# A change to a kernel

A Trainium2 kernel in Tile. Each change is traced through the code before it is run; then its result is given, and at the end why.

## The inputs

From the reference program:

~~~python
D_MODEL = 2048
BATCH = 1
SEQ = 512
DEPTH = 1
NSA_WIDTH = D_MODEL // 2
GLA_WIDTH = D_MODEL - NSA_WIDTH
MIX_WIDTH = NSA_WIDTH + GLA_WIDTH
NSA_HEAD_DIM = 64
NSA_HEADS = NSA_WIDTH // NSA_HEAD_DIM
NSA_KV_HEADS = 4
NSA_Q_PER_KV = NSA_HEADS // NSA_KV_HEADS
CMP_BLOCK = 32
CMP_STRIDE = 16
SEL_BLOCK = 64
N_SEL = 16
WINDOW = 512
N_BRANCH = 3
GLA_HEADS = 4
GLA_DV = GLA_WIDTH // GLA_HEADS
GLA_DK = GLA_DV // 2
GLA_GATE_RANK = 16
GLA_GATE_NORM = 16.0
GLA_CHUNK = 64
N_GROUPS = 4
EXPERTS_PER_GROUP = 8
N_EXPERTS = N_GROUPS * EXPERTS_PER_GROUP
TOP_K = 2
EXPERT_FF = D_MODEL // 4
MOE_BLOCK = 128
EPS = 1e-6
NEG = -1e30
FORCE = 1e30
IN_SPLITS = (NSA_HEADS * NSA_HEAD_DIM,
             2 * N_BRANCH * NSA_KV_HEADS * NSA_HEAD_DIM,
             N_BRANCH * NSA_HEADS,
             GLA_HEADS * GLA_DK,
             GLA_HEADS * GLA_DK,
             GLA_HEADS * GLA_DV,
             GLA_HEADS * GLA_DV,
             GLA_GATE_RANK)
~~~

The reference program's inputs, by name, type and shape:

~~~text
x: float32 [1, 512, 2048]
c: float32 [1, 2048]
w_ada: float32 [1, 2048, 12288]
b_ada: float32 [1, 12288]
norm1_w: float32 [1, 2048]
w_in: float32 [1, 2048, 5696]
cmp_pos_k: float32 [1, 32, 64]
cmp_w1_k: float32 [1, 2048, 64]
cmp_w2_k: float32 [1, 64, 64]
cmp_pos_v: float32 [1, 32, 64]
cmp_w1_v: float32 [1, 2048, 64]
cmp_w2_v: float32 [1, 64, 64]
gla_w_gate2: float32 [1, 16, 512]
gla_b_gate: float32 [1, 512]
gla_norm_w: float32 [1, 256]
w_out: float32 [1, 2048, 2048]
norm2_w: float32 [1, 2048]
w_router_group: float32 [1, 2048, 4]
b_router_group: float32 [1, 4]
w_router_expert: float32 [1, 2048, 32]
b_router_expert: float32 [1, 32]
w_expert_gate: float32 [1, 32, 2048, 512]
w_expert_up: float32 [1, 32, 2048, 512]
w_expert_down: float32 [1, 32, 512, 2048]
norm_f_w: float32 [2048]
~~~

## The kernel

This version passes the check below. Parts that the changes do not touch are left out, as marked.

~~~python
from contextlib import ExitStack
import concourse.bass as bass
import concourse.tile as tile
from concourse import mybir
from concourse.bass import ds
from concourse._compat import with_exitstack
F32 = mybir.dt.float32
F32R = mybir.dt.float32r
BF = mybir.dt.bfloat16
I32 = mybir.dt.int32
U8 = mybir.dt.uint8
AF = mybir.ActivationFunctionType
OP = mybir.AluOpType
AX = mybir.AxisListType
PSUM = bass.MemoryType.PSUM
DRAM = bass.MemoryType.DRAM
S = 512
D = 2048
NT = S // 128
KT = D // 128
EPS = 1e-6
FAR = -1e33
BIG = 3e38
NE = 32
FF = 512
CAPS = (32, 64)
NSMALL = 16
WARM = 6
O_Q, O_KC, O_VC, O_KS, O_VS, O_KW, O_VW = 0, 1024, 1280, 1536, 1792, 2048, 2304
O_GATE, O_GQ, O_GK, O_GV, O_OG, O_LR = 2560, 2608, 3120, 3632, 4656, 5680
@with_exitstack
def block_kernel(ctx, tc, a, out, dbg=None, stop=None):
    nc = tc.nc
    dbg = dbg or {}
    def dump(name, ap):
        if name in dbg:
            nc.sync.dma_start(dbg[name], ap)
# ... lines 38 to 41 left out
    consts = ctx.enter_context(tc.tile_pool(name="consts", bufs=1))
    big = ctx.enter_context(tc.tile_pool(name="big", bufs=1))
    ring = ctx.enter_context(tc.tile_pool(name="ring", bufs=4))
    dram = ctx.enter_context(tc.tile_pool(name="dram", bufs=1, space=DRAM))
    def raw_tile(shape):
        return ring.tile(shape, F32, name="raw")
    ident = consts.tile([128, 128], F32, name="ident")
    ones = consts.tile([128, 128], F32, name="ones")
    mhalf = consts.tile([128, 8], F32, name="mhalf")
    colv = consts.tile([128, 70], F32, name="colv")
    bada = consts.tile([128, 96], F32, name="bada")
    modc = consts.tile([128, 6, KT], F32, name="modc")
    csil = consts.tile([128, KT], F32, name="csil")
    s1 = consts.tile([128, KT], F32, name="s1")
    w2c = consts.tile([128, KT], F32, name="w2c")
    colp = consts.tile([128, 4, 12], F32, name="colp")
    modp = consts.tile([128, 2, 4, 4], F32, name="modp")
    w2p = consts.tile([128, 4, 4], F32, name="w2p")
# ... lines 60 to 62 left out
    nc.gpsimd.affine_select(ident, ident, pattern=[[1, 128]], compare_op=OP.not_equal,
                            fill=1.0, base=0, channel_multiplier=-1)
    def rsqrt_small(dst, src, shape, mul):
        p, f = shape
        nc.vector.tensor_scalar(dst, src, mul, EPS, op0=OP.mult, op1=OP.add)
        nc.gpsimd.tensor_tensor(dst, dst, mhalf[:p, :f], OP.pow)
    def two_parts(name, shape):
        return [[big.tile([128, *shape], F32R, name=f"{name}{w}{n}", tag=f"{w}{n}") for n in range(4)]
                for w in ("hi", "lo")]
    hthi, htlo = two_parts("ht", (4, S))
    P1 = ExitStack()
    psA = P1.enter_context(tc.tile_pool(name="psA", bufs=1, space=PSUM))
    def pj():
        return psA.tile([128, 512], F32, name="pj", bufs=2)
    def sc():
        return psA.tile([128, 512], F32, name="sc", bufs=3)
    def pt():
        return psA.tile([128, 512], F32, name="pt", bufs=2)
    def pv():
        return psA.tile([128, 512], F32, name="pv", bufs=1)
    wsp = P1.enter_context(tc.tile_pool(name="wsp", bufs=4))
    PA = ExitStack()
    accp = PA.enter_context(tc.tile_pool(name="accp", bufs=5))
    st = ExitStack()
    stp = st.enter_context(tc.tile_pool(name="stp", bufs=1))
    xnT = stp.tile([128, KT, S], F32, name="xnT")
    vrow = stp.tile([70, 128], F32, name="vrow")
    brow = stp.tile([96, 128], F32, name="brow")
# ... lines 91 to 97 left out
    prow4 = stp.tile([12, 512], F32, name="prow4")
    nc.scalar.dma_start(prow4[0:8], a["b_ada"][0, 3 * D:5 * D].rearrange("(a b) -> a b", b=512))
    nc.scalar.dma_start(prow4[8:12], a["norm2_w"][0].rearrange("(a b) -> a b", b=512))
    ps = pt()
    nc.tensor.transpose(ps[:, 0:70], vrow, ident[:70, :70])
    nc.vector.tensor_copy(colv, ps[:, 0:70])
    ps = pt()
    nc.tensor.transpose(ps[:, 0:96], brow, ident[:96, :96])
    nc.vector.tensor_copy(bada, ps[:, 0:96])
    ps = pt()
# ... lines 108 to 111 left out
    def ada_macs(q, k0, nk, ps=None):
        w = 128 * nk
        nr = 16 // nk
        acc = accp.tile([128, 512], F32, name="acc")[:, 0:w]
        c0 = q * D + 128 * k0
# ... lines 117 to 134 left out
    def ada_sums(q, accs):
        ps = pt()
        for c in range(4):
            nc.tensor.matmul(ps[32 * c:32 * c + 32], ones[:, 0:32], accs[c], start=True, stop=True)
        row = accp.tile([128, 512], F32, name="acc")
# ... lines 140 to 153 left out
    def ada_two(k0, nk):
        cols = slice(k0, k0 + nk)
        for q in (1, 0):
# ... lines 157 to 159 left out
            row = accp.tile([128, 512], F32, name="acc")[:, 0:128 * nk]
# ... lines 161 to 168 left out
    def ada_steps(q):
        accs = []
        for cc in range(4):
            accs.append((yield from ada_macs(q, 4 * cc, 4)))
        ada_sums(q, accs)
        if q == 4:
            nc.vector.scalar_tensor_tensor(w2c, modc[:, 4, :], 1.0, colv[:, 32:48], op0=OP.add, op1=OP.mult)
            nc.vector.scalar_tensor_tensor(w2p.rearrange("p n j -> p j n"), modp[:, 1].rearrange("p n j -> p j n"), 1.0,
                                           colp[:, :, 8:12], op0=OP.add, op1=OP.mult)
    def run(gen):
        while True:
            try:
                next(gen)
            except StopIteration as e:
                return e.value
    ss1 = stp.tile([128, NT], F32, name="ss1")
    r1 = stp.tile([128, NT], F32, name="r1")
    xts = []
    for i in range(NT):
        xt = raw_tile([128, D])
        nc.sync.dma_start(xt, x[i * 128:(i + 1) * 128, :])
        xts.append(xt)
    for i in range(NT):
        sq = stp.tile([128, D], F32, name="sq")
        nc.scalar.activation(sq, xts[i], AF.Square, accum_out=ss1[:, i:i + 1])
        rsqrt_small(r1[:, i:i + 1], ss1[:, i:i + 1], (128, 1), 1.0 / D)
        dg = stp.tile([128, 128], F32, name="dg", bufs=2)
# ... lines 196 to 204 left out
    def proj_load(parts):
        raw = raw_tile([128, KT, 128])
        n = 0
        for c0, m in parts:
            nc.sync.dma_start(raw[:, :, n:n + m], w_in[:, c0:c0 + m].rearrange("(k p) c -> p k c", p=128))
            n += m
        return raw
    first = [pj(), pj(), sc(), sc(), sc(), pv()]
    chunks = [(0, 4), (4, 4), (8, 4), (12, 4)]
    run(ada_two(*chunks[0]))
    for ci, (k0, nk) in enumerate(chunks):
        k1 = k0 + nk
        steps = 2 * chunks[ci + 1][1] if k1 < KT else 0
        nxt = ada_two(*chunks[ci + 1]) if steps else iter(())
        nc.vector.scalar_tensor_tensor(s1[:, k0:k1], modc[:, 1, k0:k1], 1.0, colv[:, 16 + k0:16 + k1],
                                       op0=OP.add, op1=OP.mult)
        rkv = stp.tile([128, 4, 512], F32, name="rkv", bufs=2)
        nc.sync.dma_start(rkv[:, 0:nk], w_in[128 * k0:128 * k1, O_KC:O_KC + 512].rearrange("(k p) c -> p k c", p=128))
        rks = stp.tile([128, 4, 256], F32, name="rks", bufs=2)
        for b0, c0 in ((0, O_KS), (128, O_VS)):
# ... lines 225 to 231 left out
        for bi in range(6):
            src = rkv[:, 0:nk, 128 * bi:128 * bi + 128] if bi < 4 else \
                rks[:, 0:nk, 128 * (bi - 4):128 * (bi - 4) + 128]
            hi = wsp.tile([128, 4, 128], F32R, name="whi")
            lo = wsp.tile([128, 4, 128], F32R, name="wlo")
# ... lines 237 to 245 left out
        for _ in nxt:
# ... lines 247 to 257 left out
    def ada_some(n):
        ada_owed[0] += n
        while ada_owed[0] >= 1:
            ada_owed[0] -= 1
            next(ada_rest, None)
    PW = ExitStack()
    wk = PW.enter_context(tc.tile_pool(name="wk", bufs=1))
    def proj(parts, raw=None):
        raw = raw or proj_load(parts)
        n = sum(m for _, m in parts)
        ps = pj()
        for p in range(4):
            hi = wsp.tile([128, 4, 128], F32R, name="whi")
            lo = wsp.tile([128, 4, 128], F32R, name="wlo")
# ... lines 272 to 281 left out
    mixd = dram.tile([KT, 128, S], F32, name="mixd")
    base = wk.tile([128, 512], F32, name="base")
# ... lines 284 to 287 left out
    cdist = wk.tile([128, NT, 32], F32, name="cdist")
# ... lines 289 to 294 left out
    rowok = wk.tile([128, 1], F32, name="rowok")
# ... lines 296 to 298 left out
    kcbd = [wk.tile([128, 64], F32, name=f"kcbd{g}") for g in range(4)]
    vcbd = [wk.tile([128, 128], F32, name=f"vcbd{g}") for g in range(4)]
# ... lines 301 to 303 left out
    def compress_shift(banks):
        a2s = []
        for pair in range(2):
            ps = banks[pair]
            for hf in range(2):
                a2 = wk.tile([128, 528], F32, name="a2", tag="s", bufs=4)
# ... lines 310 to 317 left out
    def compress_in(a2s, w1, w2, pos):
        w1t = []
        for hh in range(2):
            t = wk.tile([128, 8, 64], F32, name="cw1", tag="PT", bufs=4)
            nc.scalar.dma_start(t, w1[1024 * hh:1024 * hh + 1024].rearrange("(j p) c -> p j c", p=128))
            w1t.append(t)
        w2t = wk.tile([64, 64], F32, name="cw2", tag="cw2", bufs=2)
        nc.scalar.dma_start(w2t, w2)
        prow = wk.tile([16, 128], F32, name="cpr", tag="cpr")
        nc.scalar.dma_start(prow, pos.rearrange("(j two) d -> j (two d)", two=2))
        ps = pt()
        nc.tensor.transpose(ps[:, 0:16], prow, ident[:16, :16])
        pcol = wk.tile([128, 16], F32, name="cpc", tag="cpc", bufs=2)
        nc.vector.tensor_copy(pcol, ps[:, 0:16])
        blk = raw_tile([128, 16, 4, 32])
# ... lines 333 to 341 left out
    def compress(which, blk, w1t, w2t):
        ps = pt()
        for j in range(16):
            nc.tensor.matmul(ps[0:64, 0:128], w1t[j // 8][:, j % 8], blk[:, j], start=(j == 0), stop=(j == 15))
        u = wk.tile([64, 128], F32, name="cu", tag="pc", bufs=2)
        t = wk.tile([64, 128], F32, name="ct", tag="pc", bufs=2)
# ... lines 348 to 351 left out
        nc.scalar.activation(t, t, AF.Tanh, scale=0.7978845608028654)
        nc.vector.tensor_scalar(t, t, 1.0, 0.5, op0=OP.add, op1=OP.mult)
        nc.vector.tensor_mul(u, u, t)
        ps = pt()
# ... lines 356 to 373 left out
    glr = wk.tile([128, 512], F32, name="glr")
    nc.gpsimd.memset(glr, 0.0)
    sg = wk.tile([128, NT, 48], F32, name="sg")
    wg2 = wk.tile([128, 512], F32, name="wg2")
# ... lines 378 to 380 left out
    ps = pt()
# ... lines 382 to 386 left out
    ptc = wk.tile([128, 512], F32, name="ptc")
    nc.gpsimd.memset(ptc, 0.0)
    def k_split(ps):
        his, los = [], []
        for hf in range(2):
            h = slice(64 * hf, 64 * hf + 64)
            o = slice(64 - 64 * hf, 128 - 64 * hf)
            hi = wk.tile([128, 512], F32R, name="khi", tag="k", bufs=8)
            lo = wk.tile([128, 512], F32R, name="klo", tag="k", bufs=8)
# ... lines 396 to 402 left out
    def v_tok(ps):
        vt = wk.tile([128, 512], F32, name="vt", tag="vt", bufs=1)
        nc.scalar.copy(vt, ps)
        p2 = pt()
        for i in range(NT):
            nc.tensor.transpose(p2[:, i * 128:(i + 1) * 128], vt[:, i * 128:(i + 1) * 128], ident)
        v = wk.tile([128, NT, 128], F32, name="v", tag="v", bufs=4)
        nc.scalar.copy(v, p2.rearrange("p (i c) -> p i c", i=NT))
        return v
# ... lines 412 to 424 left out
    for pair in range(2):
        if pair:
            K = [k_split(proj([(o + 128, 128)])) for o in (O_KS, O_KW)]
            V = [v_tok(proj([(o + 128, 128)])) for o in (O_VS, O_VW)]
        else:
            K, V = [KS0, KW0], [VS0, VW0]
        for j in range(4 * pair, 4 * pair + 4):
# ... lines 432 to 434 left out
            qn = wk.tile([128, 512], F32, name="qn", tag="qn", bufs=1)
            nc.scalar.activation(qn, ps, AF.Copy, scale=0.125)
            qh = [wk.tile([128, 512], F32R, name=f"q2{r}", tag="q2", bufs=6) for r in range(2)]
            ql = wk.tile([128, 512], F32R, name="ql", tag="s", bufs=4)
# ... lines 439 to 444 left out
            for r in range(2):
                s_ = wk.tile([128, 512], F32, name="strip", tag="strip", bufs=2)
                nc.vector.tensor_scalar(s_, base, slope[2 * j + r], None, op0=OP.mult)
                strips.append(s_)
            cst = wk.tile([128, NT, 2, 32], F32, name="cst", tag="cst", bufs=1)
# ... lines 450 to 455 left out
            pc = wk.tile([128, 8, 32], F32, name="pc", tag="pc", bufs=2)
            sm = wk.tile([128, 16], F32, name="csm", tag="csm", bufs=2)
# ... lines 458 to 476 left out
            for i in range(NT):
                W = 128 * (i + 1)
                WN = max(W, 256)
                for br in range(2):
                    mx = wk.tile([128, 8], F32, name="mx", tag="mx", bufs=4)
                    ss = []
                    for r in range(2):
# ... lines 484 to 488 left out
                        s_ = wk.tile([128, 512], F32, name="s", tag="s", bufs=4)
# ... lines 490 to 502 left out
                    for r in range(2):
# ... lines 504 to 511 left out
                        p_ = wk.tile([128, 512], F32, name="PT", tag="PT", bufs=4)
# ... lines 513 to 521 left out
            mo = wk.tile([128, 512], F32, name="mo", tag="s", bufs=4)
# ... lines 523 to 530 left out
    jm = wk.tile([128, 32], F32, name="jm")
    im = wk.tile([128, 32], F32, name="im")
    pcol = wk.tile([128, 1], I32, name="pcol")
    irow = wk.tile([128, 32], I32, name="irow")
# ... lines 535 to 537 left out
    jrow = wk.tile([128, 32], I32, name="jrow")
    xrow = wk.tile([128, 32], I32, name="xrow")
    nc.vector.tensor_tensor(jrow, pcol.to_broadcast([128, 32]), irow, OP.bitwise_xor)
    masks = {}
    for m in (16, 8, 4, 2, 1, 0):
        mk = wk.tile([128, 32], F32, name=f"mk{m}")
# ... lines 544 to 554 left out
        mu = wk.tile([128, 32], U8, name=f"mu{m}")
        nc.vector.tensor_copy(mu, mk)
        masks[m] = mu
    def gt(name, tag="k", bufs=8, shape=(128, 512)):
        return wk.tile(list(shape), F32, name=name, tag=tag, bufs=bufs)
    def mix_load(q):
        nk = 4 if q < 3 else 2
        mr = raw_tile([128, 4, S])
        nc.sync.dma_start(mr[:, 0:nk], mixd[4 * q:4 * q + nk].rearrange("k p t -> p k t"))
        return q, mr, nk
    def wo_load(n, q):
        wt = raw_tile([128, 4, 512])
        nc.sync.dma_start(wt, w_out[512 * q:512 * q + 512, 512 * n:512 * n + 512].rearrange("(k p) c -> p k c", p=128))
        return wt
    for h in range(4):
        ps = pt()
# ... lines 571 to 573 left out
        nc.scalar.activation(z, ps, AF.Identity, bias=colv[:, 66 + h:67 + h])
        nc.scalar.activation(e, z, AF.Abs)
        nc.scalar.activation(e, e, AF.Exp, scale=-1.0)
        nc.scalar.activation(e, e, AF.Ln, bias=1.0)
# ... lines 578 to 584 left out
        ps = proj([(O_GQ + 128 * h, 128)])
        gq = gt("gq", "q2", 6)
        nc.scalar.activation(gq, ps, AF.Copy, scale=128.0 ** -0.5)
        ps = proj([(O_GK + 128 * h, 128)])
        gk = gt("gk", "q2", 6)
        nc.scalar.copy(gk, ps)
        AT = gt("at", "PT", 4, (128, NT, 128))
# ... lines 592 to 640 left out
        nc.scalar.activation(eb, b, AF.Exp, scale=0.0625)
# ... lines 642 to 647 left out
        nc.scalar.activation(kx, kx, AF.Exp, scale=-0.0625)
        nc.vector.tensor_mul(kx, kx, gk)
        ps = pt()
# ... lines 651 to 655 left out
        for hf in range(2):
            ps = proj([(O_GV + 256 * h + 128 * hf, 128)])
            vt = wk.tile([128, 512], F32, name="gvt", tag="vt", bufs=1)
# ... lines 659 to 701 left out
        on = []
# ... lines 703 to 718 left out
        for hf in range(2):
            mo = wk.tile([128, 512], F32, name="mo", tag="s", bufs=4)
# ... lines 721 to 727 left out
    for _ in ada_rest:
# ... lines 729 to 734 left out
    RS = ExitStack()
    x1p = RS.enter_context(tc.tile_pool(name="x1p", bufs=1, side="right"))
    mp = RS.enter_context(tc.tile_pool(name="mp", bufs=1, side="right"))
    x1 = x1p.tile([128, NT, D], F32, name="x1")
    def mix_split(q, mr, nk):
        for k in range(nk):
            kt = 4 * q + k
            nc.scalar.copy(mhi[kt // 4][:, kt % 4], mr[:, k])
            (nc.gpsimd if k == 3 else nc.vector).tensor_tensor(mlo[kt // 4][:, kt % 4], mr[:, k], mhi[kt // 4][:, kt % 4].bitcast(F32),
                                                               OP.subtract)
    def row_chunk(col, n, pool, tag, bufs, psum):
        ps = psum()
        for j in range(4):
            nc.tensor.transpose(ps[:, 128 * j:128 * j + 128],
                                col[:, 4 * n + j:4 * n + j + 1].to_broadcast([128, 128]), ident)
        r = pool.tile([128, 512], F32, name=tag, tag=tag, bufs=bufs)
        nc.scalar.copy(r, ps)
        return r
    lgc = consts.tile([128, 36], F32, name="lgc")
    wr2 = mp.tile([128, KT, 36], F32, name="wr2")
    def sm(name, shape, dt=F32, tag=None):
        return mp.tile(list(shape), dt, name=name, tag=tag or name)
    def wo_products(kt, i, hl):
        ts = slice(128 * i, 128 * i + 128)
        nc.tensor.matmul(pso[i], mhi[kt // 4][:, kt % 4, ts], hl[0], start=(kt == 0), stop=False)
        nc.tensor.matmul(pso[i], mhi[kt // 4][:, kt % 4, ts], hl[1], start=False, stop=False)
        nc.tensor.matmul(pso[i], mlo[kt // 4][:, kt % 4, ts], hl[0], start=False, stop=(kt == KT - 1))
    ada_rest = ada_steps(5)
    ssp = sm("ssp", (128, NT, 4))
    r2 = sm("r2", (128, NT))
# ... lines 765 to 767 left out
    for n in range(4):
        cs = slice(512 * n, 512 * n + 512)
# ... lines 770 to 774 left out
        for q in range(4):
# ... lines 776 to 786 left out
            for k in range(4):
                hi = wsp.tile([128, 512], F32R, name="ohi", tag="whi")
                lo = wsp.tile([128, 512], F32R, name="olo", tag="wlo")
# ... lines 790 to 810 left out
        for i in range(NT):
# ... lines 812 to 815 left out
            jk = mp.tile([128, 512], F32, name="jk", tag="xe", bufs=3)
            nc.scalar.activation(jk, x1[:, i, cs], AF.Square, accum_out=ssp[:, i, n:n + 1])
            if n == 3:
# ... lines 819 to 821 left out
                for j in range(4):
                    c = 512 * n + 128 * j
                    nc.tensor.transpose(ps[:, 128 * j:128 * j + 128], x1[:, i, c:c + 128], ident)
                zT = mp.tile([128, 512], F32, name="zT", tag="xe", bufs=3)
                zc = nc.scalar.copy(zT, ps)
                for j in range(4):
                    nc.tensor.matmul(plg[0:36, 128 * i:128 * i + 128], wr2[:, 12 + j], zT[:, 128 * j:128 * j + 128],
                                     start=False, stop=(j == 3), skip_group_check=True)
                lgT = mp.tile([36, 128], F32, name="lgT", tag="lgT", bufs=2)
                nc.vector.tensor_copy(lgT, plg[0:36, 128 * i:128 * i + 128])
# ... lines 832 to 836 left out
        for j in range(4 if n < 3 else 0):
# ... lines 838 to 841 left out
            zT = mp.tile([128, 512], F32, name="zT", tag="xe", bufs=3)
            nc.scalar.copy(zT, ps)
            nc.tensor.matmul(plg[0:36], wr2[:, 4 * n + j], zT, start=(n == 0 and j == 0), stop=False,
                             skip_group_check=True)
    dump("x1", x1)
    dump("modc2", modc)
    h2h, h2l = [None] * 4, [None] * 4
    def h2_chunk(n):
        cs = slice(512 * n, 512 * n + 512)
        h2h[n] = big.tile([128, NT, 512], F32R, name=f"h2h{n}", tag=f"hi{n}")
        h2l[n] = big.tile([128, NT, 512], F32R, name=f"h2l{n}", tag=f"lo{n}")
        for i in range(NT):
            src = x1[:, i, cs].rearrange("t (p j) -> t j p", j=4)
            hi = h2h[n][:, i].rearrange("t (j p) -> t j p", j=4)
            lo = h2l[n][:, i].rearrange("t (j p) -> t j p", j=4)
            nc.scalar.activation(hi, src, AF.Copy, scale=r2[:, i:i + 1])
            nc.vector.scalar_tensor_tensor(lo, src, r2[:, i:i + 1], hi.bitcast(F32), op0=OP.mult, op1=OP.subtract)
    h2_chunk(0)
    with tc.issue_after(tr.ins):
        ps2 = sc()
        for _ in range(WARM):
# ... lines 863 to 869 left out
    iot = sm("iot", (128, 128))
    nc.gpsimd.iota(iot, pattern=[[1, 128]], base=1, channel_multiplier=0, allow_small_or_imprecise_dtypes=True)
    c8 = sm("c8", (128, 8))
    nc.gpsimd.iota(c8, pattern=[[-1, 8]], base=8, channel_multiplier=0, allow_small_or_imprecise_dtypes=True)
    def first_max(dst, src, n, m, tmp):
        nc.vector.tensor_reduce(m, src, axis=AX.X, op=OP.max)
        nc.vector.tensor_tensor(dst, src, m[:, :, None].to_broadcast([128, n, 8]), OP.is_equal)
        nc.vector.tensor_tensor(dst, dst, c8[:, None, :].to_broadcast([128, n, 8]), OP.mult)
        nc.vector.tensor_reduce(tmp, dst, axis=AX.X, op=OP.max)
        nc.vector.tensor_tensor(dst, dst, tmp[:, :, None].to_broadcast([128, n, 8]), OP.is_equal)
    def onehot(places, cols):
        G = mp.tile([128, NT, 128], F32R, name="G", tag="G", bufs=2)
        for c0, cn, s0, sn in cols:
            ins = nc.vector.tensor_tensor(G[:, :, s0:s0 + cn * sn].rearrange("p i (e s) -> p i e s", e=cn),
                                          iot[:, None, None, 0:sn].to_broadcast([128, NT, cn, sn]),
                                          places[:, :, c0:c0 + cn, None].to_broadcast([128, NT, cn, sn]), OP.is_equal)
        return G, ins
    o1 = sm("o1", (128, NT, 40))
# ... lines 888 to 905 left out
    ps = pt()
# ... lines 907 to 914 left out
    pos1 = sm("pos1", (128, NT, NE))
# ... lines 916 to 919 left out
    nc.vector.tensor_copy(cntc, ps[0:NE, 160:161])
    dump("pos1", pos1)
    G0, g_ins = onehot(pos1, [(0, 2, 0, 64)])
    t4 = sm("t4", (128, NT, 4))
# ... lines 924 to 939 left out
    W_ = sm("W_", (128, NT, NE))
# ... lines 941 to 951 left out
    LM = ExitStack()
    lm = LM.enter_context(tc.tile_pool(name="lm", bufs=1))
    psB = LM.enter_context(tc.tile_pool(name="psB", bufs=2, space=PSUM))
    def pB(tag):
        return psB.tile([128, 512], F32, name=tag, tag=tag)
    g2b = []
    def gate_rows():
        for n in range(4):
            ps = pB("pst")
            for j in range(4):
                nc.tensor.transpose(ps[:, 128 * j:128 * j + 128],
                                    modc[:, 5, 4 * n + j:4 * n + j + 1].to_broadcast([128, 128]), ident)
            r = lm.tile([128, 512], F32, name=f"g2b{n}")
            nc.scalar.copy(r, ps)
            g2b.append(r)
    count = [0]
    def wtile():
        count[0] += 1
        early = {8: ("yz",) * 4, 9: ("yz", "T", "aT", "sg")}.get(count[0])
        if early:
            return [mp.tile([128, 512], F32, name="we", tag=t, bufs=5 if t == "yz" else 1) for t in early]
        if (count[0] - 2 * (count[0] > 9)) % 7 in (2, 4, 6):
            t = lm.tile([128, 4, 512], F32, name="raw2", bufs=3)
        else:
            t = raw_tile([128, 4, 512])
        return t
    wg_, wu_, wd_ = a["w_expert_gate"][0], a["w_expert_up"][0], a["w_expert_down"][0]
    def one(w, e):
        return w[ds(e, 1) if not isinstance(e, int) else slice(e, e + 1)]
    def load_in(w, e, n):
        t = wtile()
        src = one(w, e)[:, 512 * n:512 * n + 512].rearrange("o (p k) c -> p (o k) c", k=4)
        if isinstance(t, list):
            for k in range(4):
                nc.sync.dma_start(t[k], src[:, k])
            return t
        nc.sync.dma_start(t, src)
        return [t[:, k] for k in range(4)]
    def load_down(e, kk, hf):
        t = wtile().rearrange("p (k c) f -> p k (c f)", k=2)
        nc.sync.dma_start(t, one(wd_, e)[:, 256 * kk:256 * kk + 256, 1024 * hf:1024 * hf + 1024].rearrange(
            "o (k p) c -> p (o k) c", p=128))
        return t
    class Block:
        def __init__(self, experts, G, GW, cuts=((0, 512),)):
            self.experts, self.G, self.GW, self.cuts = experts, G, GW, cuts
            self.unit = min(sn for _, _, sn in experts)
            self.parts = [(x, s0 + u) for x, (_, s0, sn) in enumerate(experts) for u in range(0, sn, self.unit)]
            self.xe, self.xt, self.y = {}, {}, {}
        def gather(self, n, i):
            if i == 0:
                self.pg = pB("pst")
            nc.tensor.matmul(self.pg, self.G[:, i], h2h[n][:, i], start=(i == 0), stop=False)
            ins = nc.tensor.matmul(self.pg, self.G[:, i], h2l[n][:, i], start=False, stop=(i == NT - 1))
            if i == NT - 1:
                self.xe[n] = mp.tile([128, 512], F32, name="xe", tag="xe", bufs=3)
                nc.scalar.copy(self.xe[n], self.pg)
            return ins
        def turn(self, n):
            ps = pB("pst")
            xe = self.xe.pop(n)
            for j in range(4):
                ins = nc.tensor.transpose(ps[:, 128 * j:128 * j + 128], xe[:, 128 * j:128 * j + 128], ident)
            xt = self.xt[n] = mp.tile([128, 4, 128], F32, name="xt", tag="xT", bufs=3)
            for j in range(4):
                nc.scalar.activation(xt[:, j], ps[:, 128 * j:128 * j + 128], AF.Identity, scale=w2p[:, n, j:j + 1],
                                     bias=modp[:, 0, n, j:j + 1])
            return ins
        def gate_up(self, n, which):
            if n == 0 and which == 0:
                self.gu = pB("pgu"), pB("pgu")
            wts = [load_in((wg_, wu_)[which], e, n) for e, _, _ in self.experts]
            u = self.unit
            for k in range(4):
                for x, s0 in self.parts:
                    ins = nc.tensor.matmul(self.gu[which][s0:s0 + u], self.xt[n][:, k, s0:s0 + u], wts[x][k],
                                           start=(n == 0 and k == 0), stop=(n == 3 and k == 3))
            if n == 3 and which:
                self.sg = mp.tile([128, 512], F32, name="sg_", tag="sg", bufs=1)
                nc.scalar.activation(self.sg, self.gu[0], AF.Silu)
                nc.vector.tensor_mul(self.sg, self.sg, self.gu[1])
            return ins
        def weights(self):
            ps = pB("pst")
            for i in range(NT):
                ins = nc.tensor.transpose(ps[:, 128 * i:128 * i + 128], self.GW[:, i], ident)
            self.T = mp.tile([128, 512], F32R, name="T", tag="T", bufs=1)
            nc.vector.tensor_scalar(self.T, ps, 0.0, None, op0=OP.is_gt)
            jk = mp.tile([128, 512], F32, name="jk2", tag="xe", bufs=3)
            self.ws = mp.tile([128, 1], F32, name="ws", tag="ws", bufs=2)
            nc.scalar.activation(jk, ps, AF.Copy, accum_out=self.ws)
            return ins
        def turn_up(self):
            ps = pB("pst")
            for j in range(4):
                ins = nc.tensor.transpose(ps[:, 128 * j:128 * j + 128], self.sg[:, 128 * j:128 * j + 128], ident)
            self.aT = mp.tile([128, 4, 128], F32, name="aT", tag="aT", bufs=1)
            nc.scalar.copy(self.aT, ps.rearrange("p (j s) -> p j s", j=4))
            return ins
        def down(self, hf, kk):
# ... lines 1052 to 1055 left out
            for c in range(2):
# ... lines 1057 to 1061 left out
                if kk == 1:
                    n = 2 * hf + c
                    for c0, cn in self.cuts if n == 3 else ((0, 512),):
                        ys, yh, yl = (mp.tile([128, 512], dt, name="y", tag="yz", bufs=5)[:, 0:cn] for dt in (F32, F32R, F32R))
# ... lines 1066 to 1071 left out
        def scatter(self, n, i):
            for c0, cn, yh, yl in self.y[n]:
                ps = pB("pss")[:, 0:cn]
                nc.tensor.matmul(ps, self.T[:, 128 * i:128 * i + 128], yh, start=True, stop=False)
                ins = nc.tensor.matmul(ps, self.T[:, 128 * i:128 * i + 128], yl, start=False, stop=True)
                nc.vector.tensor_add(x1[:, i, c0:c0 + cn], x1[:, i, c0:c0 + cn], ps)
            return ins
    at = [None]
    def then(step, *args):
        if at[0] is None:
            at[0] = step(*args)
        else:
            with tc.issue_after(at[0].ins):
                at[0] = step(*args)
    def run_block(blk, prev, begin_next):
        for n in range(4):
            then(blk.gate_up, n, 0)
            if n < 3:
                before_gather(blk, n + 1)
                left = prev is not None and n < 2
                for i in range(NT):
                    then(blk.gather, n + 1, i)
                    if left and i in (0, 2):
                        then(prev.scatter, 2 + n, i // 2)
                if left:
                    then(prev.scatter, 2 + n, 2)
                    then(prev.scatter, 2 + n, 3)
                elif n == 2:
                    then(blk.weights)
                then(blk.turn, n + 1)
            then(blk.gate_up, n, 1)
        nxt = begin_next()
        if not g2b:
            gate_rows()
        if nxt is not None:
            for i in range(NT):
                then(nxt.gather, 0, i)
        then(blk.turn_up)
        if nxt is not None:
            then(nxt.turn, 0)
        then(blk.down, 0, 0)
        then(blk.down, 0, 1)
        then(blk.down, 1, 0)
        for i in range(NT):
            then(blk.scatter, 0, i)
        then(blk.down, 1, 1)
        for i in range(NT):
            then(blk.scatter, 1, i)
        return nxt
    poss = sm("poss", (128, NT, NE))
    Ws = sm("Ws", (128, NT, NE))
# ... lines 1123 to 1136 left out
    def sort_experts():
        nc.vector.scalar_tensor_tensor(key, cnt[0:NE], float(NE), erow[0:NE], op0=OP.mult, op1=OP.add)
        nc.vector.tensor_scalar(key[:, 0:2], key[:, 0:2], 1e6, None, op0=OP.add)
        nc.vector.scalar_tensor_tensor(keyc, cntc, float(NE), ecol, op0=OP.mult, op1=OP.add)
        nc.vector.tensor_scalar(keyc[0:2], keyc[0:2], 1e6, None, op0=OP.add)
        nc.vector.tensor_scalar(perm, key, keyc, 0.0, op0=OP.is_lt, op1=OP.add, accum_out=rank)
        nc.vector.tensor_scalar(perm, erow[0:NE], rank, None, op0=OP.is_equal)
        ps = pB("pss")
        nc.tensor.matmul(ps[:, 0:NE], ecol.to_broadcast([NE, 128]), perm, start=True, stop=True)
        nc.tensor.matmul(ps[:, NE:2 * NE], cntc.to_broadcast([NE, 128]), perm, start=True, stop=True)
        nc.vector.tensor_copy(ords, ps[:, 0:NE])
        nc.vector.tensor_copy(ordi, ords[0:1])
        nc.vector.tensor_copy(cnts, ps[:, NE:2 * NE])
        for src, dst in ((pos1, poss), (W_, Ws)):
            ps = pB("pss")
            for i in range(NT):
                nc.tensor.transpose(ps[0:NE, 128 * i:128 * i + 128], src[:, i], ident)
            tT = mp.tile([NE, 512], F32, name="tT", tag="xe", bufs=3)
            nc.scalar.copy(tT, ps[0:NE])
            ps = pB("pss")
            for i in range(NT):
                nc.tensor.matmul(ps[:, NE * i:NE * i + NE], tT[:, 128 * i:128 * i + 128], perm, start=True, stop=True)
            nc.vector.tensor_copy(dst, ps[:, 0:NT * NE].rearrange("p (i e) -> p i e", i=NT))
    def before_gather(blk, n):
        if blk is first:
            with tc.issue_after(g_ins.ins), tc.issue_after(zc.ins):
                h2_chunk(n)
                if n == 3:
                    sort_experts()
    def weighted(G, weights, cols):
        GW = mp.tile([128, NT, 128], F32, name="GW", tag="xe", bufs=3)
        for c0, cn, s0, sn in cols:
            nc.gpsimd.tensor_tensor(GW[:, :, s0:s0 + cn * sn].rearrange("p i (e s) -> p i e s", e=cn),
                                    G[:, :, s0:s0 + cn * sn].bitcast(F32).rearrange("p i (e s) -> p i e s", e=cn),
                                    weights[:, :, c0:c0 + cn, None].to_broadcast([128, NT, cn, sn]), OP.mult)
        return GW
    first = Block([(0, 0, 64), (1, 64, 64)], G0, weighted(G0, W_, [(0, 2, 0, 64)]))
    blocks = [[(NSMALL + b, 1, 0, 64), (2 * b, 2, 64, 32)] for b in range(8)]
    for q in range(3):
        blocks.insert(2 + 3 * q, [(NSMALL + 8 + 2 * q, 2, 0, 64)])
    def begin_next():
        if not blocks:
            return None
        cols = blocks.pop(0)
        G, _ = onehot(poss, cols)
        experts = [(nc.values_load(ordi[0:1, c:c + 1], engines=[mybir.EngineType.SP], min_val=0, max_val=NE - 1),
                    s0 + sn * (c - c0), sn) for c0, cn, s0, sn in cols for c in range(c0, c0 + cn)]
        return Block(experts, G, weighted(G, Ws, cols), ((0, 512),) if blocks else ((0, 256), (256, 256)))
    blk, prev = first, None
    for i in range(NT):
        then(blk.gather, 0, i)
    then(blk.turn, 0)
    while blk is not None:
        prev, blk = blk, run_block(blk, prev, begin_next)
    for n in (2, 3):
        for i in range(NT):
# ... lines 1193 to 1213 left out
    sl4 = sm("sl4", (128, NT))
    we4 = sm("we4", (128, NT))
    tov = sm("tov", (128, NT, NE), tag="om")
    def squares(n):
        for i in range(NT):
            jk = mp.tile([128, 512], F32, name="jk3", tag="xe", bufs=3)
            nc.scalar.activation(jk, x1[:, i, 512 * n:512 * n + 512], AF.Square, accum_out=ssp[:, i, n:n + 1])
# ... lines 1221 to 1223 left out
    with tc.For_i(0, n_reg, 1):
# ... lines 1225 to 1228 left out
        e_reg = nc.values_load(ei[0:1, 0:1], engines=[mybir.EngineType.SP], min_val=0, max_val=NE - 1)
# ... lines 1230 to 1235 left out
        nc.vector.tensor_reduce(sl4, tov, axis=AX.X, op=OP.add)
        nc.vector.tensor_scalar(sl4, sl4, bse, None, op0=OP.subtract)
        nc.vector.tensor_tensor(tov, Ws, selb, OP.mult)
        nc.vector.tensor_reduce(we4, tov, axis=AX.X, op=OP.add)
        G = mp.tile([128, NT, 128], F32R, name="G", tag="G", bufs=2)
        GW = mp.tile([128, NT, 128], F32, name="GW", tag="xe", bufs=3)
        for i in range(NT):
            nc.vector.tensor_scalar(G[:, i], iot, sl4[:, i:i + 1], None, op0=OP.is_equal)
            nc.vector.tensor_scalar(GW[:, i], G[:, i].bitcast(F32), we4[:, i:i + 1], None, op0=OP.mult)
        blk = Block([(e_reg, 0, 128)], G, GW)
        for n in range(4):
            for i in range(NT):
                blk.gather(n, i)
            blk.turn(n)
# ... lines 1250 to 1262 left out
    ssf = sm("ssf", (128, NT))
    nc.vector.tensor_reduce(ssf, ssp, axis=AX.X, op=OP.add)
    rsqrt_small(ssf, ssf, (128, NT), 1.0 / D)
    nfb = []
    for n in range(4):
        ps = pB(("pst", "pd")[n % 2])
# ... lines 1269 to 1271 left out
        r = mp.tile([128, 512], F32, name="nfb", tag="xT", bufs=3)
# ... lines 1273 to 1275 left out
    for hf in range(2):
        for i in range(NT):
            for n in (2 * hf, 2 * hf + 1):
                cs = slice(512 * n, 512 * n + 512)
                nc.vector.scalar_tensor_tensor(o[i][:, cs], x1[:, i, cs], ssf[:, i:i + 1], nfb[n],
                                               op0=OP.mult, op1=OP.mult)
                nc.sync.dma_start(out[0, 128 * i:128 * i + 128, cs], o[i][:, cs])
    LM.close()
    RS.close()
_INS = ['x', 'c', 'w_ada', 'b_ada', 'norm1_w', 'w_in', 'cmp_pos_k', 'cmp_w1_k', 'cmp_w2_k', 'cmp_pos_v',
# ... lines 1286 to 1288 left out
def kernel(**inputs):
# ... lines 1290 to 1294 left out
    for name in _INS:
        arr = _np.ascontiguousarray(inputs[name])
        arrays[f"in_{name}_dram"] = arr
        args[name] = nc.dram_tensor(f"in_{name}_dram", arr.shape, mybir.dt.from_np(arr.dtype),
                                    kind="ExternalInput").ap()
    out = nc.dram_tensor("out_0_dram", (1, S, D), F32, kind="ExternalOutput").ap()
# ... lines 1301 to 1305 left out
~~~

## The check

Each version is built for the chip and then run in the instruction-level simulator with its race detector on. The run must end, and the outputs must be finite and agree with the reference within bounds. A version can fail by a data race, a semaphore race, a deadlock, NaN or inf, wrong values, a read of memory that it has not written, or a refusal by the build. The simulator fills memory that was never written with NaN and refuses most reads of bytes that still belong to an earlier tile. Tile gives a tile its slot at its first write; tiles of one tag take their slots in the order in which the code first writes them, while other ready work may be reordered; a deadlock over slots is found when the kernel is built.

## Change 1, to the kernel above

~~~diff
--- before.py
+++ after.py
@@ -751,7 +751,7 @@
         nc.scalar.copy(r, ps)
         return r
     lgc = consts.tile([128, 36], F32, name="lgc")
-    wr2 = mp.tile([128, KT, 36], F32, name="wr2")
+    wr2 = mp.tile([128, KT, 36], F32, name="wr2", tag="G", bufs=1)
     def sm(name, shape, dt=F32, tag=None):
         return mp.tile(list(shape), dt, name=name, tag=tag or name)
     def wo_products(kt, i, hl):
@@ -823,7 +823,7 @@
                     c = 512 * n + 128 * j
                     nc.tensor.transpose(ps[:, 128 * j:128 * j + 128], x1[:, i, c:c + 128], ident)
                 zT = mp.tile([128, 512], F32, name="zT", tag="xe", bufs=3)
-                zc = nc.scalar.copy(zT, ps)
+                nc.scalar.copy(zT, ps)
                 for j in range(4):
                     nc.tensor.matmul(plg[0:36, 128 * i:128 * i + 128], wr2[:, 12 + j], zT[:, 128 * j:128 * j + 128],
                                      start=False, stop=(j == 3), skip_group_check=True)
@@ -845,18 +845,6 @@
                              skip_group_check=True)
     dump("x1", x1)
     dump("modc2", modc)
-    h2h, h2l = [None] * 4, [None] * 4
-    def h2_chunk(n):
-        cs = slice(512 * n, 512 * n + 512)
-        h2h[n] = big.tile([128, NT, 512], F32R, name=f"h2h{n}", tag=f"hi{n}")
-        h2l[n] = big.tile([128, NT, 512], F32R, name=f"h2l{n}", tag=f"lo{n}")
-        for i in range(NT):
-            src = x1[:, i, cs].rearrange("t (p j) -> t j p", j=4)
-            hi = h2h[n][:, i].rearrange("t (j p) -> t j p", j=4)
-            lo = h2l[n][:, i].rearrange("t (j p) -> t j p", j=4)
-            nc.scalar.activation(hi, src, AF.Copy, scale=r2[:, i:i + 1])
-            nc.vector.scalar_tensor_tensor(lo, src, r2[:, i:i + 1], hi.bitcast(F32), op0=OP.mult, op1=OP.subtract)
-    h2_chunk(0)
     with tc.issue_after(tr.ins):
         ps2 = sc()
         for _ in range(WARM):
@@ -878,12 +866,14 @@
         nc.vector.tensor_reduce(tmp, dst, axis=AX.X, op=OP.max)
         nc.vector.tensor_tensor(dst, dst, tmp[:, :, None].to_broadcast([128, n, 8]), OP.is_equal)
     def onehot(places, cols):
-        G = mp.tile([128, NT, 128], F32R, name="G", tag="G", bufs=2)
+        G = mp.tile([128, NT, 128], F32, name="G", tag="G", bufs=1)
         for c0, cn, s0, sn in cols:
-            ins = nc.vector.tensor_tensor(G[:, :, s0:s0 + cn * sn].rearrange("p i (e s) -> p i e s", e=cn),
+            nc.vector.tensor_tensor(G[:, :, s0:s0 + cn * sn].rearrange("p i (e s) -> p i e s", e=cn),
                                           iot[:, None, None, 0:sn].to_broadcast([128, NT, cn, sn]),
                                           places[:, :, c0:c0 + cn, None].to_broadcast([128, NT, cn, sn]), OP.is_equal)
-        return G, ins
+        GR = mp.tile([128, NT, 128], F32, name="GR", tag="GR", bufs=2)
+        nc.vector.tensor_tensor(GR, G, r2[:, :, None].to_broadcast([128, NT, 128]), OP.mult)
+        return G, GR
     o1 = sm("o1", (128, NT, 40))
     m1 = sm("m1", (128, NT, 5))
     tm = sm("tm", (128, NT, 5))
@@ -919,7 +909,7 @@
     nc.vector.tensor_copy(cnt, ps[:, 128:160])
     nc.vector.tensor_copy(cntc, ps[0:NE, 160:161])
     dump("pos1", pos1)
-    G0, g_ins = onehot(pos1, [(0, 2, 0, 64)])
+    G0, GR0 = onehot(pos1, [(0, 2, 0, 64)])
     t4 = sm("t4", (128, NT, 4))
     w1 = sm("w1", (128, NT))
     w2 = sm("w2", (128, NT))
@@ -966,15 +956,17 @@
             g2b.append(r)
     count = [0]
     def wtile():
+        at = count[0]
         count[0] += 1
-        early = {8: ("yz",) * 4, 9: ("yz", "T", "aT", "sg")}.get(count[0])
+        early = {0: ("yz",) * 4, 8: ("yz", "T", "aT", "sg")}.get(at)
         if early:
             return [mp.tile([128, 512], F32, name="we", tag=t, bufs=5 if t == "yz" else 1) for t in early]
-        if (count[0] - 2 * (count[0] > 9)) % 7 in (2, 4, 6):
-            t = lm.tile([128, 4, 512], F32, name="raw2", bufs=3)
-        else:
-            t = raw_tile([128, 4, 512])
-        return t
+        at = (at - 1 - (at > 8)) % 11
+        if at in (0, 1, 2, 7):
+            return big.tile([128, 4, 512], F32, name="raw3", tag=f"lo{min(at, 3)}")
+        if at > 7:
+            return lm.tile([128, 4, 512], F32, name="raw2", bufs=3)
+        return raw_tile([128, 4, 512])
     wg_, wu_, wd_ = a["w_expert_gate"][0], a["w_expert_up"][0], a["w_expert_down"][0]
     def one(w, e):
         return w[ds(e, 1) if not isinstance(e, int) else slice(e, e + 1)]
@@ -992,30 +984,24 @@
         nc.sync.dma_start(t, one(wd_, e)[:, 256 * kk:256 * kk + 256, 1024 * hf:1024 * hf + 1024].rearrange(
             "o (k p) c -> p (o k) c", p=128))
         return t
+    acc = [big.tile([128, NT, 512], F32, name=f"acc{n}", tag=f"hi{n}") for n in range(4)]
     class Block:
-        def __init__(self, experts, G, GW, cuts=((0, 512),)):
-            self.experts, self.G, self.GW, self.cuts = experts, G, GW, cuts
+        def __init__(self, experts, GR, GW, src=None, cuts=((0, 512),)):
+            self.experts, self.GR, self.GW, self.cuts = experts, GR, GW, cuts
+            self.src = acc if src is None else src
             self.unit = min(sn for _, _, sn in experts)
             self.parts = [(x, s0 + u) for x, (_, s0, sn) in enumerate(experts) for u in range(0, sn, self.unit)]
-            self.xe, self.xt, self.y = {}, {}, {}
-        def gather(self, n, i):
-            if i == 0:
+            self.xt, self.y = {}, {}
+        def gather(self, n, j):
+            if j == 0:
                 self.pg = pB("pst")
-            nc.tensor.matmul(self.pg, self.G[:, i], h2h[n][:, i], start=(i == 0), stop=False)
-            ins = nc.tensor.matmul(self.pg, self.G[:, i], h2l[n][:, i], start=False, stop=(i == NT - 1))
-            if i == NT - 1:
-                self.xe[n] = mp.tile([128, 512], F32, name="xe", tag="xe", bufs=3)
-                nc.scalar.copy(self.xe[n], self.pg)
-            return ins
-        def turn(self, n):
-            ps = pB("pst")
-            xe = self.xe.pop(n)
-            for j in range(4):
-                ins = nc.tensor.transpose(ps[:, 128 * j:128 * j + 128], xe[:, 128 * j:128 * j + 128], ident)
-            xt = self.xt[n] = mp.tile([128, 4, 128], F32, name="xt", tag="xT", bufs=3)
-            for j in range(4):
-                nc.scalar.activation(xt[:, j], ps[:, 128 * j:128 * j + 128], AF.Identity, scale=w2p[:, n, j:j + 1],
-                                     bias=modp[:, 0, n, j:j + 1])
+                self.xt[n] = mp.tile([128, 4, 128], F32, name="xt", tag="xT", bufs=3)
+            ps = self.pg[:, 128 * j:128 * j + 128]
+            for i in range(NT):
+                ins = nc.tensor.matmul(ps, x1[:, i, 512 * n:512 * n + 512].rearrange("t (p j) -> t j p", j=4)[:, j],
+                                       self.GR[:, i], start=(i == 0), stop=(i == NT - 1))
+            nc.scalar.activation(self.xt[n][:, j], ps, AF.Identity, scale=w2p[:, n, j:j + 1],
+                                 bias=modp[:, 0, n, j:j + 1])
             return ins
         def gate_up(self, n, which):
             if n == 0 and which == 0:
@@ -1074,7 +1060,8 @@
                 ps = pB("pss")[:, 0:cn]
                 nc.tensor.matmul(ps, self.T[:, 128 * i:128 * i + 128], yh, start=True, stop=False)
                 ins = nc.tensor.matmul(ps, self.T[:, 128 * i:128 * i + 128], yl, start=False, stop=True)
-                nc.vector.tensor_add(x1[:, i, c0:c0 + cn], x1[:, i, c0:c0 + cn], ps)
+                nc.vector.tensor_add(acc[n][:, i, c0 - 512 * n:c0 - 512 * n + cn],
+                                     self.src[n][:, i, c0 - 512 * n:c0 - 512 * n + cn], ps)
             return ins
     at = [None]
     def then(step, *args):
@@ -1087,28 +1074,23 @@
         for n in range(4):
             then(blk.gate_up, n, 0)
             if n < 3:
-                before_gather(blk, n + 1)
+                if n == 2 and blk is first:
+                    sort_experts()
                 left = prev is not None and n < 2
-                for i in range(NT):
-                    then(blk.gather, n + 1, i)
-                    if left and i in (0, 2):
-                        then(prev.scatter, 2 + n, i // 2)
-                if left:
-                    then(prev.scatter, 2 + n, 2)
-                    then(prev.scatter, 2 + n, 3)
-                elif n == 2:
+                for j in range(4):
+                    then(blk.gather, n + 1, j)
+                    if left:
+                        then(prev.scatter, 2 + n, j)
+                if n == 2:
                     then(blk.weights)
-                then(blk.turn, n + 1)
             then(blk.gate_up, n, 1)
         nxt = begin_next()
         if not g2b:
             gate_rows()
         if nxt is not None:
-            for i in range(NT):
-                then(nxt.gather, 0, i)
+            for j in range(4):
+                then(nxt.gather, 0, j)
         then(blk.turn_up)
-        if nxt is not None:
-            then(nxt.turn, 0)
         then(blk.down, 0, 0)
         then(blk.down, 0, 1)
         then(blk.down, 1, 0)
@@ -1157,20 +1139,15 @@
             for i in range(NT):
                 nc.tensor.matmul(ps[:, NE * i:NE * i + NE], tT[:, 128 * i:128 * i + 128], perm, start=True, stop=True)
             nc.vector.tensor_copy(dst, ps[:, 0:NT * NE].rearrange("p (i e) -> p i e", i=NT))
-    def before_gather(blk, n):
-        if blk is first:
-            with tc.issue_after(g_ins.ins), tc.issue_after(zc.ins):
-                h2_chunk(n)
-                if n == 3:
-                    sort_experts()
     def weighted(G, weights, cols):
         GW = mp.tile([128, NT, 128], F32, name="GW", tag="xe", bufs=3)
         for c0, cn, s0, sn in cols:
             nc.gpsimd.tensor_tensor(GW[:, :, s0:s0 + cn * sn].rearrange("p i (e s) -> p i e s", e=cn),
-                                    G[:, :, s0:s0 + cn * sn].bitcast(F32).rearrange("p i (e s) -> p i e s", e=cn),
+                                    G[:, :, s0:s0 + cn * sn].rearrange("p i (e s) -> p i e s", e=cn),
                                     weights[:, :, c0:c0 + cn, None].to_broadcast([128, NT, cn, sn]), OP.mult)
         return GW
-    first = Block([(0, 0, 64), (1, 64, 64)], G0, weighted(G0, W_, [(0, 2, 0, 64)]))
+    first = Block([(0, 0, 64), (1, 64, 64)], GR0, weighted(G0, W_, [(0, 2, 0, 64)]),
+                  [x1[:, :, 512 * n:512 * n + 512] for n in range(4)])
     blocks = [[(NSMALL + b, 1, 0, 64), (2 * b, 2, 64, 32)] for b in range(8)]
     for q in range(3):
         blocks.insert(2 + 3 * q, [(NSMALL + 8 + 2 * q, 2, 0, 64)])
@@ -1178,14 +1155,13 @@
         if not blocks:
             return None
         cols = blocks.pop(0)
-        G, _ = onehot(poss, cols)
+        G, GR = onehot(poss, cols)
         experts = [(nc.values_load(ordi[0:1, c:c + 1], engines=[mybir.EngineType.SP], min_val=0, max_val=NE - 1),
                     s0 + sn * (c - c0), sn) for c0, cn, s0, sn in cols for c in range(c0, c0 + cn)]
-        return Block(experts, G, weighted(G, Ws, cols), ((0, 512),) if blocks else ((0, 256), (256, 256)))
+        return Block(experts, GR, weighted(G, Ws, cols), cuts=((0, 512),) if blocks else ((0, 256), (256, 256)))
     blk, prev = first, None
-    for i in range(NT):
-        then(blk.gather, 0, i)
-    then(blk.turn, 0)
+    for j in range(4):
+        then(blk.gather, 0, j)
     while blk is not None:
         prev, blk = blk, run_block(blk, prev, begin_next)
     for n in (2, 3):
@@ -1217,7 +1193,7 @@
     def squares(n):
         for i in range(NT):
             jk = mp.tile([128, 512], F32, name="jk3", tag="xe", bufs=3)
-            nc.scalar.activation(jk, x1[:, i, 512 * n:512 * n + 512], AF.Square, accum_out=ssp[:, i, n:n + 1])
+            nc.scalar.activation(jk, acc[n][:, i], AF.Square, accum_out=ssp[:, i, n:n + 1])
     for n in range(4):
         squares(n)
     n_reg = nc.values_load(nov[0:1, 0:1], min_val=0, max_val=40)
@@ -1237,16 +1213,15 @@
         nc.vector.tensor_scalar(sl4, sl4, bse, None, op0=OP.subtract)
         nc.vector.tensor_tensor(tov, Ws, selb, OP.mult)
         nc.vector.tensor_reduce(we4, tov, axis=AX.X, op=OP.add)
-        G = mp.tile([128, NT, 128], F32R, name="G", tag="G", bufs=2)
+        GR = mp.tile([128, NT, 128], F32, name="GR", tag="GR", bufs=2)
         GW = mp.tile([128, NT, 128], F32, name="GW", tag="xe", bufs=3)
         for i in range(NT):
-            nc.vector.tensor_scalar(G[:, i], iot, sl4[:, i:i + 1], None, op0=OP.is_equal)
-            nc.vector.tensor_scalar(GW[:, i], G[:, i].bitcast(F32), we4[:, i:i + 1], None, op0=OP.mult)
-        blk = Block([(e_reg, 0, 128)], G, GW)
+            nc.vector.tensor_scalar(GR[:, i], iot, sl4[:, i:i + 1], r2[:, i:i + 1], op0=OP.is_equal, op1=OP.mult)
+            nc.vector.tensor_scalar(GW[:, i], iot, sl4[:, i:i + 1], we4[:, i:i + 1], op0=OP.is_equal, op1=OP.mult)
+        blk = Block([(e_reg, 0, 128)], GR, GW)
         for n in range(4):
-            for i in range(NT):
-                blk.gather(n, i)
-            blk.turn(n)
+            for j in range(4):
+                blk.gather(n, j)
             for which in range(2):
                 blk.gate_up(n, which)
         blk.weights()
@@ -1277,7 +1252,7 @@
         for i in range(NT):
             for n in (2 * hf, 2 * hf + 1):
                 cs = slice(512 * n, 512 * n + 512)
-                nc.vector.scalar_tensor_tensor(o[i][:, cs], x1[:, i, cs], ssf[:, i:i + 1], nfb[n],
+                nc.vector.scalar_tensor_tensor(o[i][:, cs], acc[n][:, i], ssf[:, i:i + 1], nfb[n],
                                                op0=OP.mult, op1=OP.mult)
                 nc.sync.dma_start(out[0, 128 * i:128 * i + 128, cs], o[i][:, cs])
     LM.close()
~~~

### Trace

1. Hunks in order.
 - `wr2` joins tag "G" with bufs=1. `zc` is dropped. `h2h`, `h2l`, `h2_chunk` go.
 - `onehot` makes an F32 `G` (one slot) and `GR` = G·r2 (tag "GR", two slots).
 - `wtile` gets a new rotation: "yz"/"T"/"aT"/"sg", `lo0..lo3`, ring, "raw2".
 - `acc` takes tags `hi0..hi3`. `Block` gets `GR` and `src`. `gather(n, j)` makes the transposed product directly; `turn` goes.
 - `scatter` writes `acc[n]` from `self.src[n]`.
 - `run_block` loops j, and calls `sort_experts` bare. `before_gather` goes.
 - `squares`, the overflow loop and the final multiply use `acc`, `GR`.

2. Space. Tag "G" held 2·2048 B and `wr2` 16·36·4 = 2304 B, together 6400 B. Now tag "G" is max(2304, 2048) = 2304 B and "GR" 2·2048 = 4096 B, again 6400 B. `acc` is 4·512·4 = 8192 B, the size of the tile that tag had; `raw3` likewise. Nothing grows.

3. Can `G` get the single slot that `wr2` owns? The last reads of `wr2` are the matmuls with `wr2[:, 12 + j]` at n = 3, written before `onehot(pos1, ...)`, and `pos1` derives from the routing after those products. The slot is released with no need of G. G1, made in `begin_next`, follows G0, whose readers are the `GR` multiply and `weighted`; both are traced before. No cycle.

4. Is all of `G` written before `nc.vector.tensor_tensor(GR, G, r2[...])` reads it? First cols (0,2,0,64): 0..127. A mixed block: (.,1,0,64) gives 0..63 and (.,2,64,32) gives 64..127. A pair block: (.,2,0,64) gives 0..127. Full each time. `r2` has all four columns by then: the removed `h2_chunk(0)` read `r2[:, i:i+1]` for i = 0..3 at an earlier point of the code. Both inputs are SBUF tiles starting at partition 0, so the quadrant hang on VectorE does not arise.

5. Values of the gather. The stationary operand is `x1[t, i, 512n + 4p + j]` as [128 t, 128 p], element step 4; the moving operand is `GR[:, i]` as [128 t, 128 slots]. The output at partition p, slot s is Σ x1·r2·G, for column 512n+4p+j. Formerly `hi` was stored at j·128+p from the same column and transposed by `turn`, with `w2p[:, n, j]` and `modp[:, 0, n, j]` afterwards. The same element reaches `xt[:, j]`. Both operands are F32, so there is no mix with F32R. The weight loads "(p k) c" use rows 4p+k of the chunk and `gate_up` takes `xt[:, k]`, which agrees.

6. PSUM. `pg` is one bank of 512 fp32, with four groups at columns 0, 128, 256, 384. Does start=True of group j=1 hurt j=0? The Trainium skill's PSUM page says `first_mm` clears bits over the bank × quadrants and not data; group j has finished its four matmuls before j+1 starts, since TensorE matmuls keep program order. The activation reading columns of j=0 and the matmul writing j=1 share a bank; Tile serialises two engines on one bank of one tensor. Between the pieces only `prev.scatter` is placed, on "pss", so `pg` at two "pst" slots is not overtaken.

7. Does `x1` stay the original for all gathers? No printed write to `x1` remains after the change: `scatter` writes `acc`. First block: n=0, i=0 gives acc[0][:,0] = x1 slice + ps. Its n=2,3 scatters occur in the next `run_block` at n=0,1, four each (j = 0..3), matching the former four. The second block's scatter(0, i) comes later and reads `acc[0]`, which the first block wrote for all i. The same holds for n=2,3: prev scatters precede the next block's own. So `acc` is written before every read; the later `src` is `acc`.

8. Column indices in scatter: `c0` was absolute in x1, so `c0 - 512 * n` falls in 0..511. Last block n=3: c0 = 1536 and 1792, giving 0..255 and 256..511. `down` is partly left out; the old absolute use fixes `c0`.

9. `wtile` by hand. at=0: four "yz". at=1,2,3 give 0,1,2: lo0, lo1, lo2. at=4..7 give 3..6: ring. at=8: "yz","T","aT","sg". at=9 gives 7: lo3. at=10..12 give 8..10: raw2. at=13 gives 0: lo0. Could `load_down` receive the list and fail on `.rearrange`? The first block makes 2·8 = 16 input loads, at 0..15, before any down load, so both lists go to `load_in`. The list at 8 is `gate_up(2, 0)`, expert 0, whose matmuls precede `weights` claiming "T"; `sg` and `aT` come later still. "yz" takes 4 + 1 = 5 slots, free before the first `y`.

10. Can `lo` or `hi` slots still hold data? Their former tenants are `mlo`/`mhi`, last read by `wo_products`, ahead in the code. `acc` keeps `hi`, and `raw3` never uses it. The deciding lines that create the `o` tiles are left out; nothing printed puts them under those tags.

11. `sort_experts` no longer sits under `issue_after`. Could it run too early or lock slots? Its data edges remain: `cnt`, `cntc`, `pos1`, `W_`. It uses "pss", first touched here since prev is None. On "xe" (3 slots) `GW0` is live until `weights`; two `tT` fit beside it, then `jk2`, then GW1. `poss`, `Ws`, `ordi` are written before `begin_next`. The removed edges were only order hints.

12. "xT" with 3 slots: `xt[n]` in use and `xt[n+1]` being made, two live. With `nxt.gather(0, j)` before `turn_up`, xt[3] of the old block has had its `gate_up`. No cycle.

13. Overflow loop: `GR` = (iot == sl4)·r2 and `GW` = (iot == sl4)·we4, two [128,1] fp32 scalars each, which share a dtype as VectorE asks. All four i are written. Its weight tiles come from the same tags, allocated and read inside the body. The squares and final product read `acc`, complete after the last scatters. Leftover uses of `zc`, `g_ins` or `h2h` appear in no printed line.

14. Weighing: no fault was met. The riskiest new access is the read of `self.src[n]` against the first write of `acc[n]`, closed by the first block's `src` of x1 slices. Next is the list from `wtile`, closed by the 16 input loads. The forecast is a pass, the remaining doubt lying in the omitted lines.

Verdict before the run: it passes the check (chance of passing: 85 in 100).

### Result

The version passed the check.

## Why change 1 passed

A near version deadlocked:

~~~text
DeadlockException: Deadlock detected!
Tile we_9924 (needed by I-9928, InstDMACopy from kernel.py::978) is waiting for a slot of tag 'T' of pool 'mp' (bufs=1); all of that tag's slots are held by T_9900.
Tile G_10952 (needed by I-10953, InstTensorTensor from kernel.py::871) is waiting for a slot of tag 'G' (without tag= or offset=, a tile's tag is its name) of pool 'mp' (bufs=1); all of that tag's slots are held by G_10448.
Tile raw_10161 (needed by I-10162, InstDMACopy from kernel.py::980) is waiting for a slot of tag 'raw' (without tag= or offset=, a tile's tag is its name) of pool 'ring' (bufs=4); all of that tag's slots are held by raw_10053, raw_10067, raw_10119, raw_9931.
[cut]
~~~

From that version to this one:

~~~diff
--- before.py
+++ after.py
@@ -957,14 +957,14 @@
     count = [0]
     def wtile():
+        at = count[0]
         count[0] += 1
-        early = {12: ("yz",) * 4, 13: ("yz", "T", "aT", "sg")}.get(count[0])
+        early = {0: ("yz",) * 4, 8: ("yz", "T", "aT", "sg")}.get(at)
         if early:
             return [mp.tile([128, 512], F32, name="we", tag=t, bufs=5 if t == "yz" else 1) for t in early]
-        at = (count[0] - 2 * (count[0] > 13)) % 11
-        if at in (3, 6, 9):
+        at = (at - 1 - (at > 8)) % 11
+        if at in (0, 1, 2, 7):
+            return big.tile([128, 4, 512], F32, name="raw3", tag=f"lo{min(at, 3)}")
+        if at > 7:
             return lm.tile([128, 4, 512], F32, name="raw2", bufs=3)
-        if at in (2, 5, 8, 0):
-            n = (2, 5, 8, 0).index(at)
-            return big.tile([128, 4, 512], F32, name="raw3", tag=f"lo{n}")
         return raw_tile([128, 4, 512])
     wg_, wu_, wd_ = a["w_expert_gate"][0], a["w_expert_up"][0], a["w_expert_down"][0]
~~~

The easiest place to break is the borrowing of tag "T" by a weight load. "T" has one slot, and `weights` writes `self.T` into it. The slot stays held until the block's last `scatter`.

In the first block `gate_up` makes two loads per call, and `then(blk.weights)` comes at n = 2, between `gate_up(2, 0)` and `gate_up(2, 1)`. Ten loads precede it. The line `early = {0: ("yz",) * 4, 8: ("yz", "T", "aT", "sg")}.get(at)` puts the borrowing at the ninth load, in `gate_up(2, 0)`. Its tile is therefore first written before `self.T`, and its matmuls free the slot.

The near version borrowed at `count[0]` 13, the first load of `gate_up(3, 0)`, after `weights`. Its message says so: `we_9924` waits for tag 'T', held by `T_9900`. `T_9900` is freed only by `scatter`, which needs `down`, which needs the finished `gate_up(3, ...)`, which needs `we_9924`. The waits on `G_10448` and the four `raw` tiles are likely downstream.

The deciding rule, first writes of one tag in code order over `bufs` slots, comes from the stated check; the message shows it.

The trace in hindsight. The forecast was right. Step 9 decided it: it placed the list load at `at` = 8 in `gate_up(2, 0)`, ahead of `weights`, and counted 16 input loads before any `load_down`. Recounted, both hold, as do the rotation and the 6400 bytes of step 2.

Step 10 rested partly on left-out lines, namely where `mhi`, `mlo` and `o` get their tags. Step 8 relied on the partly left-out `down`. The pass settles the slot questions of steps 3, 9, 11 and 12 for the build, and the values of steps 5, 7 and 8 within the check's bounds. Behaviour on a chip was not run.

To carry over. When a load borrows a single-slot tag from a later tile of the same block, count the loads up to the call that first writes that tile, and check that the borrowing comes before it whenever the tile's release depends on that load.
